# A change to a kernel

A Trainium2 kernel in raw Bass. Each change is traced through the code before it is run; then its result is given, and at the end why.

## The inputs

From the reference program:

~~~python
D_MODEL = 1024
BATCH = 1
SEQ = 256
DEPTH = 2
HEAD_DIM = 64
GROUP_W = D_MODEL // 4
MIX_W = 4 * GROUP_W
DIFF_HEADS = GROUP_W // HEAD_DIM
DIFF_QK_DIM = HEAD_DIM // 2
CONV_W = GROUP_W
CONV_KERNEL = 31
GMLP_HEADS = GROUP_W // HEAD_DIM
GMLP_W = GROUP_W
CHUNK = 128
FOX_HEADS = GROUP_W // HEAD_DIM
FOX_W = GROUP_W
D_FF = ((8 * D_MODEL // 3 + 127) // 128) * 128
Q_BLOCK = 128
N_MOD = 9
EPS = 1e-6
NEG_INF = -1e30
DIFF_Q0 = 0
DIFF_K0 = DIFF_Q0 + DIFF_HEADS * 2 * DIFF_QK_DIM
DIFF_V0 = DIFF_K0 + DIFF_HEADS * 2 * DIFF_QK_DIM
CONV0 = DIFF_V0 + DIFF_HEADS * HEAD_DIM
GMLP0 = CONV0 + 2 * CONV_W
FOX_Q0 = GMLP0 + 2 * GMLP_W
FOX_K0 = FOX_Q0 + FOX_W
FOX_V0 = FOX_K0 + FOX_W
FOX_F0 = FOX_V0 + FOX_W
IN_COLS = FOX_F0 + FOX_HEADS
HG_HEADS = 4
HG_DK = 128
HG_DV = 128
HG_WIDTH = HG_HEADS * HG_DK
HG_CHUNK = 64
AT_HEADS = 8
AT_KV_HEADS = 2
AT_HEAD_DIM = 64
AT_WIDTH = AT_HEADS * AT_HEAD_DIM
AT_KV_WIDTH = AT_KV_HEADS * AT_HEAD_DIM
WINDOW = 128
ATT_BLOCK = 128
def setup_inputs(seed=0):
    out = dict(first_inputs(seed))
    for name, value in second_inputs(seed + 1).items():
        if name != "x":
            out[name + "_2"] = value
    return out
def setup_inputs(seed=0):
    import zlib
    import numpy as np
    out = dict(_drawn_inputs(seed))
    spreads = {}
    factors = {'diff_qk_g': 5.321,
     'diff_out_g': 3.071,
     'conv_b': 4.621,
     'conv_norm_g': 3.65,
     'conv_norm_b': 8.0,
     'gmlp_norm_g': 7.01,
     'gmlp_norm_b': 8.0,
     'fox_qk_g': 8.0}
    for name, (base, spread) in spreads.items():
        noise = np.random.default_rng([zlib.crc32(name.encode()), seed]).standard_normal(out[name].shape)
        drawn = base * np.exp(spread * noise) if base else spread * noise
        out[name] = __import__('jax').numpy.asarray(drawn.astype(out[name].dtype))
    for name, factor in factors.items():
        out[name] = (out[name] * factor).astype(out[name].dtype)
    return out
~~~

## The kernel

This version passes the check below. Parts that the changes do not touch are left out, as marked.

~~~python
from contextlib import ExitStack
import concourse.bass as bass
from concourse import mybir
ALU = mybir.AluOpType
ACT = mybir.ActivationFunctionType
AX = mybir.AxisListType
F32 = mybir.dt.float32
F32R = mybir.dt.float32r
BF16 = mybir.dt.bfloat16
I32 = mybir.dt.int32
U8 = mybir.dt.uint8
P = 128
# ... lines 13 to 18 left out
PARTS = ("ffn", "mix", "ffn")
SUBS = 12
# ... lines 21 to 28 left out
def program(nc, x, c, ada_w, ada_b, norm_g, ffn1_w_in, ffn1_w_out, ffn2_w_in, ffn2_w_out, w_in, w_out,
# ... lines 30 to 34 left out
    S = x.shape[1]
    KC = D // P
    DFF = ffn1_w_out.shape[1]
    GROUPS = DFF // 256
    UNIT = 2048
    LOADED = 64
    CONVK = conv_w.shape[1]
    FFN_UNITS = 3 * GROUPS
    UNITS = {("ffn", 0): FFN_UNITS, ("ffn", 1): FFN_UNITS, ("mix", 0): 15, ("mix", 1): 27}
    NU = [sum(UNITS[(p, b)] for p in PARTS) for b in range(2)]
    assert all(n % 3 == 0 for n in NU) and S == 256 and D == 1024 and LAYERS == 2
    with ExitStack() as ctx:
# ... lines 47 to 49 left out
        raw = sb("raw", [P, 3, UNIT])
        whi = sb("whi", [P, 3, UNIT], F32R)
        wlo = sb("wlo", [P, 3, UNIT], F32R)
# ... lines 53 to 108 left out
        lasth, lastl = xh[:, 0:4, P:2 * P], xl[:, 0:4, P:2 * P]
# ... lines 110 to 161 left out
        ps = ctx.enter_context(nc.psum_tensor("ps", [P, 8, 512], F32))
        ACC, PVB, XT, HT, MB = 2, 5, 6, 6, 7
# ... lines 164 to 166 left out
        hi_done, lo_done, unit_used = sem("hi_done"), sem("lo_done"), sem("unit_used")
# ... lines 168 to 184 left out
        acc_done, h_ready, sq_ready, ysq_ready = sem("acc_done"), sem("h_ready"), sem("sq_ready"), sem("ysq_ready")
# ... lines 186 to 189 left out
        ht_done, hidh_ready, hid_ready = sem("ht_done"), sem("hidh_ready"), sem("hid_ready")
        tail_turned, tail_hidh, tail_hid = sem("tail_turned"), sem("tail_hidh"), sem("tail_hid")
# ... lines 192 to 203 left out
        def half4(w, l, half, at):
            v = w.rearrange("l (h c p) n -> (l h) p c n", c=4, p=P)
            return v[2 * l + half:2 * l + half + 1, :, :, bass.ds(at, 256)].rearrange("l p c n -> p (l c) n")
# ... lines 207 to 217 left out
        class Layer:
# ... lines 219 to 222 left out
            def unit(self, k, i=0):
                return self.u0 + k + 3 * i
# ... lines 225 to 228 left out
            def ffn(self, j):
                return 2 * (2 * self.b + self.l) + j // 2
# ... lines 231 to 234 left out
        def parts(blk):
            k = 0
            for j, kind in enumerate(PARTS):
                yield kind, j, k
                k += UNITS[(kind, blk)]
        LAST = [L.unit(k0 + UNITS[(kind, L.b)] - 1) for L in layers() for kind, _, k0 in parts(L.b)]
        def acc_ready(eng, n, a):
            if a:
                eng.wait_ge(unit_used, LAST[n] + 4)
            else:
                eng.wait_ge(acc_done, n + 1)
# ... lines 246 to 290 left out
        def _(sp):
# ... lines 292 to 298 left out
            def load(L, k, pieces, i=0):
                sp.wait_ge(lo_done, L.unit(k, i) + 1)
# ... lines 301 to 303 left out
            def whole(form, k, src):
                return [(form(raw, k % 3), src)]
# ... lines 306 to 312 left out
            for L in layers():
                for kind, j, k0 in parts(L.b):
                    n, l = L.sub(j), L.l
                    m = n + 1 if n < 5 else 0
                    if kind == "ffn":
# ... lines 318 to 324 left out
                        def gu(k, half, at, i=0):
                            t = as4(raw, k % 3)
                            load(L, k, [(t[:, :, 0:256], half4(wg, l, half, at)),
                                        (t[:, :, 256:512], half4(wu, l, half, at + ug))], i)
# ... lines 329 to 336 left out
                        def group(i, two=None, odd=0):
                            tiles = m and two is not None
                            gu(k0 + 2, 0, i * 256 + 256, i)
                            if n == 0 and two is None and i == 0:
# ... lines 341 to 346 left out
                            load(L, k0 + 4, whole(as2, k0 + 4, rows2(wd, l, i, GROUPS)), i)
                            if tiles:
                                tile_of(two, odd, 2)
                            if n == 0 and two is not None:
# ... lines 351 to 356 left out
                        if m:
# ... lines 358 to 361 left out
                            group(GROUPS - 2)
                        else:
                            with sp.Fori(0, GROUPS - 1) as i:
                                group(i)
                        load(L, k0 + FFN_UNITS - 1, whole(as2, k0 + FFN_UNITS - 1, rows2(wd, l, GROUPS - 1, GROUPS)))
# ... lines 367 to 375 left out
                    if L.b == 0:
                        for i, (name, col, form) in enumerate(ZU1):
                            k = k0 + i
                            if form == "F":
                                with nc.allow_non_contiguous_dma(reason="four columns of forget logits"):
                                    load(L, k, [(as8(raw, k % 3)[:, :, 0:4], cols8(w_in, l, col, 4))])
# ... lines 382 to 387 left out
                    else:
                        for i, (name, col, form) in enumerate(ZU2):
                            k = k0 + i
                            if form == "Q":
                                v = w_in_2.rearrange("l (c p) n -> l p c n", p=P)
                                d = as8(raw, k % 3).rearrange("p c (h g d) -> p c h g d", h=2, g=2)
# ... lines 394 to 404 left out
            for a in range(2):
                sp.wait_ge(h_ready, 4 * (SUBS - 1) + 2 * a + 2)
# ... lines 407 to 442 left out
        def _(pe):
# ... lines 444 to 451 left out
            def split_ready(L, k, i=0):
                pe.wait_ge(lo_done, L.unit(k, i) + 4)
            st = Steps(pe, pe_step)
            pe.drain().then_inc(unit_used, 3)
# ... lines 456 to 489 left out
                for q in range(4):
                    ins = pe.matmul(ps[:, XT + f, q * P:q * P + P],
                                    xs[:, a, 512 * f + q * P:512 * f + q * P + P], ident[:, :], is_transpose=True,
                                    start=(q == 0), stop=True, skip_group_check=True)
                ins.then_inc(xt_done, 1)
            def rest_x(n, a, f):
                pe.wait_ge(xh_ready, 4 * n + 2 * a + f + 1)
                pe.matmul(ps[:, XT + f, :], minus[:, :], xh[:, 4 * f:4 * f + 4, a * P:a * P + P], start=False, stop=True,
                          skip_group_check=True).then_inc(rest_done, 1)
            def ffn(L, n, j, k0):
                g0, h0, m = L.ffn(j) * GROUPS, L.ffn(j) * (GROUPS - 1), (n + 1 if n < 5 else 0)
                def gate_up(k, a, half):
                    wh, wl = as4(whi, k % 3), as4(wlo, k % 3)
                    t = slice(a * P, a * P + P)
                    for q in range(4):
                        kc = 4 * half + q
                        ins = tok3(ps[:, a, :], xh[:, kc, t], xl[:, kc, t], wh[:, q, :], wl[:, q, :],
                                   start=(kc == 0), stop=(kc == KC - 1))
                    return ins
                def gate_up_first(k, a, half, part):
                    wh, wl = as4(whi, k % 3), as4(wlo, k % 3)
# ... lines 511 to 516 stand in the diff
                            ins = pe.matmul(ps[:, a, :], xh[:, kc, t], wh[:, q, :], start=False, stop=False)
                        else:
                            ins = pe.matmul(ps[:, a, :], xl[:, kc, t], wh[:, q, :], start=False, stop=(kc == KC - 1))
                    return ins
                def turn_last(a):
                    pe.wait_ge(h32_ready, 2 * (g0 + GROUPS - 1) + a + 1)
                    for f in range(2):
                        ins = pe.transpose(ps[:, HT + a, f * P:f * P + P],
                                           hid32[:, a, f * P:f * P + P], ident[:, :])
                    ins.then_inc(tail_turned, 1)
                def turn_hid(g):
                    pe.wait_ge(h32_ready, 2 * (g0 + g) + 2)
                    for f in range(2):
                        for a in range(2):
                            ins = pe.transpose(ps[:, HT, f * S + a * P:f * S + a * P + P],
                                               hid32[:, a, f * P:f * P + P], ident[:, :])
                    ins.then_inc(ht_done, 1)
                def down(k, a, fs=(0, 1), last=False):
                    wh, wl = as2(whi, k % 3), as2(wlo, k % 3)
                    t = slice(a * P, a * P + P)
                    for f in fs:
                        ah, al = hidh[:, f, t], hidl[:, f, t]
                        if last:
                            ah, al = lasth[:, 2 * a + f, :], lastl[:, 2 * a + f, :]
                        for b in range(2):
                            ins = tok3(ps[:, ACC + 2 * a + b, :], ah, al,
                                       wh[:, f, 512 * b:512 * b + 512], wl[:, f, 512 * b:512 * b + 512],
                                       skip_group_check=True)
                    return ins
                def zero_sums():
                    for b in range(4):
                        pe.matmul(ps[:, ACC + b, :], zerow[:, :], zerow[:, 0:1].to_broadcast([P, 512]), start=True,
                                  stop=True, skip_group_check=True)
                if n == 0:
                    pe.wait_ge(consts_ready, 1)
# ... lines 552 to 573 stand in the diff
                gate_up_first(k0 + 1, 1, 1, 1).then_inc(unit_used, 1)
                if n == 0:
                    pe.wait_ge(setup_kept, 1)
                    zero_sums()
                def group(i, k, g, sums=None, last=False):
                    if not isinstance(i, int):
                        k, g = k0, i
                    ki = 0 if isinstance(i, int) else i
                    between = sums or (lambda q: None)
                    split_ready(L, k + 2, ki)
                    pe.wait_ge(h32_ready, 2 * (g0 + g) + 1)
                    gate_up(k + 2, 0, 0)
                    between(0)
                    pe.wait_ge(h32_ready, 2 * (g0 + g) + 2)
                    gate_up(k + 2, 1, 0).then_inc(unit_used, 1)
                    between(1)
                    turn_hid(g)
                    split_ready(L, k + 3, ki)
                    gate_up(k + 3, 0, 1).then_inc(gu_ready, 1)
                    between(2)
                    gate_up(k + 3, 1, 1).then_inc(unit_used, 1)
                    between(3)
                    split_ready(L, k + 4, ki)
                    pe.wait_ge(hid_ready, h0 + g + 1)
                    if last:
                        return
                    down(k + 4, 0)
                    between(4)
                    down(k + 4, 1).then_inc(unit_used, 1)
                    between(5)
                with pe.Fori(0, GROUPS - 3) as i:
                    group(i, None, None)
                k = k0 + 3 * (GROUPS - 3)
                group(0, k, GROUPS - 3, (lambda q: modulation(m, q)) if m else None)
                group(0, k + 3, GROUPS - 2, (lambda q: gate0(q) if q < 2 else None) if n == 0 else None, True)
                k += 7
                down(k, 0, (0,))
                turn_last(0)
                down(k, 0, (1,))
                if m:
                    pe.wait_ge(mod_read, SUMS[m] + 6)
                if n == 0:
                    pe.wait_ge(gate0_read, 2)
                turn_last(1)
                split_ready(L, k + 1)
                pe.wait_ge(tail_hid, 2 * L.ffn(j) + 1)
                down(k + 1, 0, last=True).then_inc(acc_done, 1)
                down(k, 1).then_inc(unit_used, 1)
                pe.wait_ge(tail_hid, 2 * L.ffn(j) + 2)
                down(k + 1, 1, last=True).then_inc(unit_used, 1)
            def scores(L, st, q, k, base, width, gates=False):
                out_of = [lambda h: sc0[:, h, :], lambda h: sc1[:, h, :]]
                if gates:
                    for b in range(3):
                        ins = pe.matmul(ps[:, 2 + b, :], zerow[:, :], zerow[:, 0:1].to_broadcast([P, 512]), start=True, stop=True,
                                        skip_group_check=True)
                    st(ins)
                last = None
                for r0 in sorted({base(h)[0] for h in range(4)}):
                    if last is not None:
                        st(last)
                    for h in range(4):
# ... lines 636 to 638 left out
                        for qb in range(2):
                            last = pe.matmul(out_of[qb](h), q[r0:r0 + width, ch, qb * P:qb * P + P],
                                             k(r0, width, ch)[:, 0:P * (qb + 1)], start=not gates, stop=True,
                                             skip_group_check=gates)
                if gates:
                    st(last)
                    for h in range(4):
                        for qb in range(2):
# ... lines 647 to 649 left out
                            last = pe.matmul(o, sel[0:4, h, 0:P], gcum[0:4, 1, 0:keys], start=False, stop=True,
                                             skip_group_check=True)
                last.then_inc(s["scores"], 1)
# ... lines 653 to 671 left out
            def token_unit(n, k0, i, a):
                wh, wl = as8(whi, (k0 + i) % 3), as8(wlo, (k0 + i) % 3)
# ... lines 674 to 679 left out
            def first_units(L, n, k0):
                turn_x(n, 0, 0)
                turn_x(n, 0, 1)
                rest_x(n, 0, 0)
                rest_x(n, 0, 1)
                split_ready(L, k0)
                token_unit(n, k0, 0, 0)
                split_ready(L, k0 + 1)
# ... lines 688 to 690 left out
                rest_x(n, 1, 0)
                rest_x(n, 1, 1)
                token_unit(n, k0, 0, 1).then_inc(unit_used, 1)
                token_unit(n, k0, 1, 1).then_inc(unit_used, 1)
            def unit_z(L, n, k0, i, form):
                k = k0 + i
                split_ready(L, k)
                pe.wait_ge(z_copied[L.b], L.l * NZ[L.b] + i - 1)
                wh, wl = as8(whi, k % 3), as8(wlo, k % 3)
# ... lines 700 to 714 left out
                ins.then_inc(unit_used, 1)
            def mix1(L, n, j, k0):
# ... lines 717 to 756 left out
                def branch(q, order):
                    wh, wl = as4(whi, (at + q) % 3), as4(wlo, (at + q) % 3)
                    split_ready(L, at + q)
                    for r, kcs in order:
                        for kc in kcs:
                            if q >= 2:
                                ah, al = xh[:, kc, :], xl[:, kc, :]
                            elif kc < 2:
# ... lines 765 to 771 left out
                    ins.then_inc(unit_used, 1)
                def project(u, a):
                    k = at + 4 + u
                    split_ready(L, k)
                    pe.wait_ge(s["mixed"], 4 * l + u + 1)
                    wh, wl = as2(whi, k % 3), as2(wlo, k % 3)
                    t = slice(a * P, a * P + P)
# ... lines 779 to 826 left out
                project(0, 1).then_inc(unit_used, 1)
                project(1, 0)
                project(1, 1).then_inc(unit_used, 1)
                project(2, 0)
                project(3, 0).then_inc(acc_done, 1)
                project(2, 1).then_inc(unit_used, 1)
                project(3, 1).then_inc(unit_used, 1)
            def mix0(L, n, j, k0):
# ... lines 835 to 847 left out
                def taps(first, last):
                    for d in range(first, last):
# ... lines 850 to 859 left out
                def project(e, a):
                    k, u = at + e, ORDER[e]
                    split_ready(L, k)
                    wh, wl = as2(whi, k % 3), as2(wlo, k % 3)
                    t = slice(a * P, a * P + P)
# ... lines 865 to 919 left out
                project(0, 1).then_inc(unit_used, 1)
                modulation(m, 1)
                project(1, 1).then_inc(unit_used, 1)
# ... lines 923 to 926 left out
                project(2, 1).then_inc(unit_used, 1)
                modulation(m, 4)
                pe.wait_ge(s["o"], seq(L, OUTS, 4))
                project(3, 0).then_inc(acc_done, 1)
                modulation(m, 5)
                project(3, 1).then_inc(unit_used, 1)
            for L in layers():
                for kind, j, k0 in parts(L.b):
                    (ffn if kind == "ffn" else mix1 if L.b else mix0)(L, L.sub(j), j, k0)
        @block.scalar
        def _(act):
# ... lines 938 to 955 left out
            def hi(L, k, i=0):
                act.wait_ge(raw_loaded[k % 3], LOADED * L.turn(k, i) + LOADED)
                act.wait_ge(unit_used, L.unit(k, i) + 1)
                if L.b == 0 and unit_form(L, k) == "F":
                    act.activation(as8(whi, k % 3)[:, :, 0:4], as8(raw, k % 3)[:, :, 0:4],
                                   ACT.Copy).then_inc(hi_done, 1)
                else:
                    act.activation(whi[:, k % 3, :], raw[:, k % 3, :], ACT.Copy).then_inc(hi_done, 1)
            def used(L, k, i=0):
                act.wait_ge(unit_used, L.unit(k, i) + 4)
            def square(n, a, f):
                act.wait_ge(h_ready, 4 * (n - 1) + 2 * a + f + 1)
                act.activation(junk[:, f, :], h[:, a, 512 * f:512 * f + 512], ACT.Square, scale=1.0 / 32,
                               accum_out=ssq[:, 2 * a + f:2 * a + f + 1]).then_inc(sq_ready, 1)
            def post_square(n, a, f, scale):
                if f == 0:
                    acc_ready(act, n, a)
                if a:
                    act.wait_ge(ysq_ready, 4 * (n - 6) + f + 1)
                    if n < SUBS - 1:
                        act.wait_ge(sq_ready, 4 * (n + 1) + f + 1)
                act.activation(junk[:, f, :], ps[:, ACC + 2 * a + f, :], ACT.Square, scale=scale,
                               accum_out=psq[:, 2 * a + f:2 * a + f + 1]).then_inc(ysq_ready, 1)
            def upper_x(n, a, f):
                act.wait_ge(xt_done, 4 * n + 2 * a + f + 1)
                act.activation(xh[:, 4 * f:4 * f + 4, a * P:a * P + P],
                               ps[:, XT + f, :].rearrange("p (c t) -> p c t", c=4), ACT.Copy).then_inc(xh_ready, 1)
            def lower_x(n, a, f):
                act.wait_ge(rest_done, 4 * n + 2 * a + f + 1)
                act.activation(xl[:, 4 * f:4 * f + 4, a * P:a * P + P],
                               ps[:, XT + f, :].rearrange("p (c t) -> p c t", c=4), ACT.Copy).then_inc(x_ready, 1)
            def boundary(n, L, k0):
                post = n - 1 if n > 6 else None
                scale = 1.0 / 32 if (n - 1) % 3 == 1 else 1.0 / 16
                if post is not None:
                    post_square(post, 0, 0, scale)
                    post_square(post, 0, 1, scale)
                if n == SUBS:
                    post_square(post, 1, 0, scale)
                    post_square(post, 1, 1, scale)
                    return
                square(n, 0, 0)
                square(n, 0, 1)
# ... lines 999 to 1006 stand in the diff
                    lower_x(n, 0, 0)
                    lower_x(n, 0, 1)
                    square(n, 1, 0)
                    square(n, 1, 1)
                elif post is None:
                    lower_x(n, 0, 0)
                    square(n, 1, 0)
                    upper_x(n, 0, 1)
                    square(n, 1, 1)
                    lower_x(n, 0, 1)
                else:
                    lower_x(n, 0, 0)
                    upper_x(n, 0, 1)
                    square(n, 1, 0)
                    lower_x(n, 0, 1)
                    square(n, 1, 1)
                hi(L, k0 + 2)
                upper_x(n, 1, 0)
                if PARTS[n % 3] == "mix":
# ... lines 1026 to 1064 left out
            def ffn(L, n, j, k0):
                g0, h0, m = L.ffn(j) * GROUPS, L.ffn(j) * (GROUPS - 1), (n + 1 if n < 5 else 0)
                def sigmoid(g, a, k=0, i=0):
                    if a:
                        act.wait_ge(unit_used, L.unit(k, i) + 4)
                    else:
                        act.wait_ge(gu_ready, g0 + g + 1)
                    act.activation(sig[:, a, :], ps[:, a, 0:256], ACT.Sigmoid).then_inc(sig_ready, 1)
                def upper(g):
                    act.wait_ge(ht_done, h0 + g + 1)
                    act.activation(hidh[:, :, :].rearrange("p f t -> p (f t)"), ps[:, HT, :],
                                   ACT.Copy).then_inc(hidh_ready, 1)
                def upper_last(a):
                    act.wait_ge(tail_turned, 2 * L.ffn(j) + a + 1)
                    act.activation(lasth[:, 2 * a:2 * a + 2, :],
                                   ps[:, HT + a, 0:S].rearrange("p (c t) -> p c t", c=2),
                                   ACT.Copy).then_inc(tail_hidh, 1)
                if n == 0:
                    hi(L, k0 + 2)
                sigmoid(0, 0)
                sigmoid(0, 1, k0 + 1)
                hi(L, k0 + 3)
                with act.Fori(0, GROUPS - 3) as i:
# ... lines 1088 to 1090 left out
                    sigmoid(i + 1, 0)
                    sigmoid(i + 1, 1, k0 + 3, i)
                    hi(L, k0 + 6, i)
                g = GROUPS - 3
# ... lines 1095 to 1101 left out
                sigmoid(g + 1, 0)
                sigmoid(g + 1, 1, k + 3)
# ... lines 1104 to 1106 left out
                if m:
                    summed(m, 4)
                    summed(m, 5)
                hi(L, k + 7)
                if n == 0:
                    gate0(0)
                    gate0(1)
                upper(g + 1)
                hi(L, k + 8)
# ... lines 1116 to 1127 stand in the diff
                st(act.activation(y, ms, ACT.Ln, bias=epsc[:, 0:1]))
                act.activation(y, y, ACT.Exp, scale=-0.5).then_inc(y_ready, 1)
            def copied(L, i):
                act.wait_ge(z_copied[L.b], L.l * NZ[L.b] + i + 1)
            def softmax(L, a, tile, sink=False):
                act.wait_ge(s["nmax"], seq(L, ROUNDS, a + 1))
                for qb in range(2):
                    for h in range(4):
                        seg = tile[:, h, P:3 * P] if qb else tile[:, h, 0:P]
                        c = 4 * qb + h
# ... lines 1138 to 1148 left out
            def mix1(L, n, j, k0):
# ... lines 1150 to 1161 left out
                def mixed(half):
                    act.wait_ge(s["branch"], 2 * l + half + 1)
                    c = 4 - 4 * half
                    for p in range(2):
                        act.activation(xo(c + 2 * p, c + 2 * p + 2), u8h[half][:, 512 * p:512 * p + 512],
# ... lines 1167 to 1347 left out
            for L in layers():
                for kind, j, k0 in parts(L.b):
# ... lines 1350 to 1352 left out
                    (ffn if kind == "ffn" else mix1 if L.b else mix0)(L, n, j, k0)
            boundary(SUBS, None, 0)
        @block.vector
        def _(dve):
            tt, ts, stt = dve.tensor_tensor, dve.tensor_scalar, dve.scalar_tensor_tensor
            st = Steps(dve, dve_step)
            dve.drain().then_inc(lo_done, 3)
# ... lines 1360 to 1385 left out
            def ada_first(ks):
                for k in ks:
# ... lines 1388 to 1392 left out
                    for c in [slice(0, 2048)] if k < KC - 1 else [slice(512 * q, 512 * q + 512) for q in (2, 3, 0, 1)]:
# ... lines 1394 to 1407 left out
            def setup_sums():
# ... lines 1409 to 1415 left out
                tt(lbt[:, 0, :], b0, lbt[:, 4, :], ALU.subtract)
                tt(lbt[:, 1, :], b1, lbt[:, 4, :], ALU.subtract).then_inc(s["lam"], 1)
# ... lines 1418 to 1423 left out
            def setup_bounds():
                dve.wait_ge(act_setup, 2)
                tt(lbt[:, 4, :], lbt[:, 2, :], lbt[:, 3, :], ALU.add).then_inc(s["lam"], 1)
                for l in range(LAYERS):
                    st(tt(lamb[:, 8 + l:9 + l], lamb[:, 4 + 2 * l:5 + 2 * l], lamb[:, 5 + 2 * l:6 + 2 * l], ALU.subtract))
                    st(ts(lamb[:, 8 + l:9 + l], lamb[:, 8 + l:9 + l], LAM_INIT[l], None, ALU.add))
            def setup_logs():
                dve.wait_ge(act_setup, 3)
                tt(la[:, 1, :], lbt[:, 1, :], lbt[:, 5, :], ALU.subtract)
                tt(l1[:, 1, :], lbt[:, 0, :], lbt[:, 5, :], ALU.subtract).then_inc(dconsts_ready, 1)
            def level_masks(part):
                gt, xi = nrm[:, 1, 0:P], nrm[:, 2, 0:P].bitcast(I32)
                xf, ge = nrm[:, 2, P:2 * P], nrm[:, 1, P:2 * P]
                if part == 0:
                    dve.wait_ge(consts2_ready, 1)
                    ts(gt, dist[:, 0:P], 0.0, None, ALU.is_lt)
                    st(tt(xi, iot2[:, 0:P], iot2[:, P:2 * P], ALU.bitwise_xor))
                    st(dve.tensor_copy(xf, xi))
                    st(ts(hmask[:, 0, :], xf, 0.0, None, ALU.is_equal))
                    st(tt(xf, xf, gt, ALU.mult))
                for n in ((1,), (2, 3, 4), (5, 6, 7))[part]:
# ... lines 1445 to 1456 stand in the diff
                    a = [as8(t, k % 3)[:, :, 0:4] for t in (wlo, raw, whi)]
                else:
                    a = [t[:, k % 3, :] for t in (wlo, raw, whi)]
                tt(a[0], a[1], a[2].bitcast(F32), ALU.subtract).then_inc(lo_done, 1)
            def used(L, k, i=0):
                dve.wait_ge(unit_used, L.unit(k, i) + 4)
            def newton(st, e, ms, y, t, r):
                dve.wait_ge(y_ready, e + 1)
# ... lines 1465 to 1468 left out
            def residual(n, a, f):
                if f == 0:
                    acc_ready(dve, n, a)
                o = ps[:, accb(n, a) + f, :]
                d = h[:, a, 512 * f:512 * f + 512]
                st(tt(rtmp[:, f, :], o, gate[:, n % 2, 512 * f:512 * f + 512], ALU.mult))
                tt(d, d, rtmp[:, f, :], ALU.add).then_inc(h_ready, 1)
            def post_scaled(n, a, f):
                dve.wait_ge(ysq_ready, 4 * (n - 6) + 2 * a + f + 1)
                if a:
                    dve.wait_ge(h_ready, 4 * n + f + 1)
                st(tt(rtmp[:, f, :], ps[:, ACC + 2 * a + f, :], gate[:, n % 2, 512 * f:512 * f + 512], ALU.mult))
            def post_root(n, a):
                return root(pstat[:, a, :], psq[:, 2 * a:2 * a + 1], psq[:, 2 * a + 1:2 * a + 2],
                            EPS if n % 3 == 1 else 4 * EPS)
            def post_residual(n, a, f, y):
                d = h[:, a, 512 * f:512 * f + 512]
                stt(d, rtmp[:, f, :], y, d, ALU.mult, ALU.add).then_inc(h_ready, 1)
            def finish(n, a):
                if n < 6:
                    residual(n, a, 0)
                    residual(n, a, 1)
                else:
                    post_scaled(n, a, 0)
                    post_scaled(n, a, 1)
                    y = post_root(n, a)
                    post_residual(n, a, 0, y)
                    post_residual(n, a, 1, y)
            def norm_root(n, a):
                dve.wait_ge(sq_ready, 4 * n + 2 * a + 2)
                root(rstat[:, a, :], ssq[:, 2 * a:2 * a + 1], ssq[:, 2 * a + 1:2 * a + 2], EPS)
            def gained(n, a, f):
                c = slice(512 * f, 512 * f + 512)
                return tt(xs[:, a, c], h[:, a, c], gain[:, c], ALU.mult)
            def scale_x(n, a, f):
                o = xs[:, a, 512 * f:512 * f + 512]
                c = slice(512 * f, 512 * f + 512)
                r = rstat[:, a, 1:2]
                if n < 6:
                    if f:
                        st(gained(n, a, f))
                    stt(o, o, r, shift[:, c], ALU.mult, ALU.add).then_inc(xs_ready, 1)
                else:
                    dve.wait_ge(gain_loaded, 16 * (n + 1))
                    stt(o, h[:, a, c], r, gain[:, c], ALU.mult, ALU.mult).then_inc(xs_ready, 1)
            def boundary(n, L, k0):
                finish(n - 1, 0)
                if n == SUBS:
                    finish(n - 1, 1)
                    return
                if n < 6:
                    dve.wait_ge(mod_read, SUMS[n] + 6)
                    gained(n, 0, 0)
                else:
                    dve.wait_ge(gate_loaded, 16 * (n - 5))
# ... lines 1524 to 1533 stand in the diff
                norm_root(n, 1)
                scale_x(n, 1, 0)
                scale_x(n, 1, 1)
            def summed(m, q):
                dve.wait_ge(mod_summed, SUMS[m] + q + 1 if m else q - 1)
                if q == 2:
                    dve.wait_ge(gain_loaded, 16 * (m + 1))
                c = slice(512 * (q - 2), 512 * (q - 2) + 512)
# ... lines 1542 to 1568 left out
                stt(accg, adag, condT[:, 2, bass.ds(k, 1)], accg, ALU.mult, ALU.add).then_inc(adag_used, 1)
            def ffn(L, n, j, k0):
                g0, h0, m = L.ffn(j) * GROUPS, L.ffn(j) * (GROUPS - 1), (n + 1 if n < 5 else 0)
                def product(g, a):
                    dve.wait_ge(sig_ready, 2 * (g0 + g) + (a + 1))
                    tt(prod[:, a, :], ps[:, a, 0:256], sig[:, a, :], ALU.mult).then_inc(prod_ready, 1)
                    dve.wait_ge(prod_ready, 2 * (g0 + g) + (a + 1))
                    tt(hid32[:, a, :], prod[:, a, :], ps[:, a, 256:512], ALU.mult).then_inc(h32_ready, 1)
                def lower(g):
                    dve.wait_ge(hidh_ready, h0 + g + 1)
                    tt(hidl[:, :, :].rearrange("p f t -> p (f t)"), ps[:, HT, :],
                       hidh[:, :, :].bitcast(F32).rearrange("p f t -> p (f t)"), ALU.subtract).then_inc(hid_ready, 1)
                def lower_last(a):
                    dve.wait_ge(tail_hidh, 2 * L.ffn(j) + a + 1)
                    c = slice(2 * a, 2 * a + 2)
                    tt(lastl[:, c, :], ps[:, HT + a, 0:S].rearrange("p (c t) -> p c t", c=2),
                       lasth[:, c, :].bitcast(F32), ALU.subtract).then_inc(tail_hid, 1)
                lo(L, k0 + 2)
                product(0, 0)
                product(0, 1)
                lo(L, k0 + 3)
                def group(i, two=None, odd=0):
                    tiles = m and two is not None
                    lo(L, k0 + 4, i)
                    if tiles:
                        ada(m, 3 * odd, two)
                    lower(i)
                    lo(L, k0 + 5, i)
                    product(i + 1, 0)
                    if tiles:
                        ada(m, 3 * odd + 1, two)
                    product(i + 1, 1)
# ... lines 1601 to 1603 left out
                    if n == 0 and two is not None:
# ... lines 1605 to 1609 left out
                else:
                    with dve.Fori(0, GROUPS - 3) as i:
                        group(i)
                g = GROUPS - 3
# ... lines 1614 to 1619 left out
                product(g + 1, 0)
                if m:
                    summed(m, 2)
                product(g + 1, 1)
# ... lines 1624 to 1628 left out
                if n == 6:
                    level_masks(1)
                lo(L, k + 7)
                lower(g + 1)
                if n == 0:
                    setup_bounds()
                if n == 6:
                    level_masks(2)
                lo(L, k + 8)
                if n == 0:
                    setup_logs()
                product(g + 2, 0)
                product(g + 2, 1)
                lower_last(0)
# ... lines 1643 to 1652 stand in the diff
                dve.wait_ge(z_copied[L.b], L.l * NZ[L.b] + i + 1)
            def logits(L, st, a, tile, mask, scale, g=None):
                dve.wait_ge(s["scores"], seq(L, ROUNDS, a + 1))
                stt(tile[:, :, 0:P], sc0, scale, mask[:, 0:P].unsqueeze(1).to_broadcast([P, 4, P]), ALU.mult, ALU.add)
                stt(tile[:, :, P:3 * P], sc1, scale, mask[:, P:3 * P].unsqueeze(1).to_broadcast([P, 4, 2 * P]),
                    ALU.mult, ALU.add).then_inc(s["scores_read"], 1)
                dve.wait_ge(s["scores_read"], seq(L, ROUNDS, a + 1))
                if g is not None:
                    for h in range(4):
# ... lines 1662 to 1665 left out
                if g is not None:
# ... lines 1667 to 1669 left out
                    tt(sinke[:, :].rearrange("p (b h) -> p b h", b=2), sk, m2, ALU.subtract)
                ts(nmx[:, :], mx[:, :], -1.0, None, ALU.mult).then_inc(s["nmax"], 1)
            def sums_of(L, st, a, g=None):
                dve.wait_ge(s["probs"], seq(L, ROUNDS, a + 1))
                if g is not None:
# ... lines 1675 to 1680 left out
            def rest_out(L, n, c0, c1, src):
                dve.wait_ge(s["outh"], seq(L, OUTS, n))
                tt(xl[:, c0:c1, :].rearrange("p c t -> p (c t)"), src,
                   xh[:, c0:c1, :].bitcast(F32).rearrange("p c t -> p (c t)"), ALU.subtract).then_inc(s["o"], 1)
# ... lines 1685 to 1693 left out
            def mix1(L, n, j, k0):
# ... lines 1695 to 1701 left out
                def spans(n):
# ... lines 1703 to 1706 left out
                    tt(e[:, :, 0:w], hc[:, :, 0:w], hc[:, :, b - 1:b].to_broadcast([P, 1024 // (2 * b), w]),
                       ALU.subtract).then_inc(s["ld"], 1)
# ... lines 1709 to 1734 left out
                def mixed(half):
                    c = 4 - 4 * half
                    for p in range(2):
                        dve.wait_ge(s["mixh"], 4 * l + 2 * half + p + 1)
                        o = slice(c + 2 * p, c + 2 * p + 2)
                        tt(xl[:, o, :].rearrange("p c t -> p (c t)"), u8h[half][:, 512 * p:512 * p + 512],
                           xh[:, o, :].bitcast(F32).rearrange("p c t -> p (c t)"), ALU.subtract).then_inc(s["mixed"], 1)
# ... lines 1742 to 1749 left out
                st(stt(u8h[1], hf, 0.0, u8h[0], ALU.min, ALU.subtract))
                tt(u8h[0], u8h[1], hf, ALU.subtract).then_inc(s["hz1"], 1)
                dve.wait_ge(s["hz1"], l + 1)
                for h in range(4):
                    seg = slice(h * S, h * S + S)
                    ts(HF[:, h, :], u8h[1][:, seg], l1[:, l, h:h + 1], la[:, l, h:h + 1], ALU.add, ALU.max)
                    ins = ts(sq8h[0][:, seg], u8h[1][:, seg], l1[:, l, h:h + 1], la[:, l, h:h + 1], ALU.add,
                             ALU.subtract)
# ... lines 1758 to 1762 left out
                for b in range(8):
                    seg = slice((b % 2) * P, (b % 2) * P + P)
# ... lines 1765 to 1810 left out
                tt(hidl[:, :, :].rearrange("p f t -> p (f t)"), ps[:, 5, :],
                   hidh[:, :, :].bitcast(F32).rearrange("p f t -> p (f t)"), ALU.subtract).then_inc(s["o"], 1)
# ... lines 1813 to 1841 left out
            def mix0(L, n, j, k0):
                l, m = L.l, n + 1
                ca2 = zt["ca"].rearrange("p (c t) -> p c t", c=2)
                def tiles(first, last):
                    for q in range(first, last):
# ... lines 1847 to 1874 left out
                mm, y, tmp, half = (lnr[:, i, :] for i in range(4))
                st(ts(mm, lnmv[:, :, 1], EPS, None, ALU.add))
                ts(y.bitcast(I32), mm.bitcast(I32), -0.5, MAGIC, ALU.mult, ALU.add)
                st(ts(half, mm, -0.5, None, ALU.mult))
                for _ in range(3):
                    st(tt(tmp, y, y, ALU.mult))
                    st(tt(tmp, tmp, half, ALU.mult))
                    st(stt(y, tmp, 1.5, y, ALU.add, ALU.mult))
                for b in range(2):
                    ins = ts(v[:, b, :], v[:, b, :], lnmv[:, b, 0:1], y[:, b:b + 1], ALU.subtract, ALU.mult)
# ... lines 1885 to 1894 left out
                st(stt(f, f, 0.0, w, ALU.min, ALU.subtract))
# ... lines 1896 to 1933 left out
                tt(s0f, s0f, s1f, ALU.subtract).then_inc(s["pnorm"], 1)
# ... lines 1935 to 1975 left out
            for L in layers():
                for kind, j, k0 in parts(L.b):
# ... lines 1978 to 1980 left out
                    (ffn if kind == "ffn" else mix1 if L.b else mix0)(L, n, j, k0)
            boundary(SUBS, None, 0)
        @block.gpsimd
        def _(pool):
# ... lines 1985 to 2040 left out
            for n in range(SUBS - 1):
# ... lines 2042 to 2069 left out
~~~

## The check

Each version is built for the chip and then run in the instruction-level simulator with its race detector on. The run must end, and the outputs must be finite and agree with the reference within bounds. A version can fail by a data race, a semaphore race, a deadlock, NaN or inf, wrong values, a read of memory that it has not written, or a refusal by the build. The simulator fills memory that was never written with NaN and refuses most reads of bytes that still belong to an earlier tile. The race detector takes semaphore waits and drains, with what follows from them, as order. Queue order serves between TensorE's matmuls and transposes, except in the row-tile case below; on another engine it does not order a compute instruction's write after an earlier compute instruction's read, whatever the distance. It also counts as data races, when nothing orders them, two engines on one PSUM bank and 32-partition quadrant, reads included; two matmuls from different row tiles of one tiling mode into one bank and quadrant; and two Pool instructions in which different Q7 cores both read or both write the same 16 partitions, the cores being counted from each operand's start partition. A wait on an engine's compute instruction covers its earlier compute instructions. Most reads of SBUF or PSUM bytes last written under another tensor's name are refused, padding included.

## Change 1, to the kernel above

~~~diff
--- before.py
+++ after.py
@@ -511,6 +511,8 @@
                     t = slice(a * P, a * P + P)
                     pe.wait_ge((xh_ready, x_ready)[part], 4 * n + 2 * a + half + 1)
                     for q in range(4):
+                        if part == 0 and q == 1:
+                            rest_x(n, a, half)
                         kc = 4 * half + q
                         if part == 0:
                             pe.matmul(ps[:, a, :], xh[:, kc, t], wl[:, q, :], start=(kc == 0), stop=False)
@@ -552,22 +554,18 @@
                     pe.wait_ge(minus_ready, 1)
                 turn_x(n, 0, 0)
                 split_ready(L, k0)
-                rest_x(n, 0, 0)
                 gate_up_first(k0, 0, 0, 0)
                 turn_x(n, 0, 1)
                 gate_up_first(k0, 0, 0, 1)
-                rest_x(n, 0, 1)
                 split_ready(L, k0 + 1)
                 gate_up_first(k0 + 1, 0, 1, 0)
                 gate_up_first(k0 + 1, 0, 1, 1).then_inc(gu_ready, 1)
                 turn_x(n, 1, 0)
                 if n:
                     zero_sums()
-                rest_x(n, 1, 0)
                 gate_up_first(k0, 1, 0, 0)
                 turn_x(n, 1, 1)
                 gate_up_first(k0, 1, 0, 1).then_inc(unit_used, 1)
-                rest_x(n, 1, 1)
                 if n == 0:
                     turn_setup()
                 gate_up_first(k0 + 1, 1, 1, 0)
@@ -999,8 +997,7 @@
                 if post is not None:
                     post_square(post, 1, 0, scale)
                     post_square(post, 1, 1, scale)
-                if PARTS[(n - 1) % 3] != "ffn":
-                    hi(L, k0 + 1)
+                hi(L, k0 + 1)
                 upper_x(n, 0, 0)
                 if PARTS[n % 3] == "mix":
                     upper_x(n, 0, 1)
@@ -1116,12 +1113,10 @@
                 if n == 0:
                     setup_log()
                 sigmoid(g + 2, 0)
-                if n < SUBS - 1:
-                    hi(L, k + 9)
                 sigmoid(g + 2, 1, k + 6)
                 upper_last(0)
                 if n < SUBS - 1:
-                    hi(L, k + 10)
+                    hi(L, k + 9)
                 upper_last(1)
             def rs(st, e, y, ms):
                 act.wait_ge(ms_ready, e + 1)
@@ -1445,12 +1440,6 @@
                     b = 1 << (n - 1)
                     st(ts(ge, xf, float(b), None, ALU.is_ge))
                     st(stt(hmask[:, n, :], xf, float(2 * b), ge, ALU.is_lt, ALU.mult))
-            def lo_part(L, k, part):
-                c = slice(1024 * part, 1024 * part + 1024)
-                dve.wait_ge(hi_done, L.unit(k) + 1)
-                ins = tt(wlo[:, k % 3, c], raw[:, k % 3, c], whi[:, k % 3, c].bitcast(F32), ALU.subtract)
-                if part:
-                    ins.then_inc(lo_done, 1)
             def lo(L, k, i=0):
                 dve.wait_ge(hi_done, L.unit(k, i) + 1)
                 if L.b == 0 and unit_form(L, k) == "F":
@@ -1524,10 +1513,7 @@
                 norm_root(n, 0)
                 scale_x(n, 0, 0)
                 scale_x(n, 0, 1)
-                if PARTS[(n - 1) % 3] != "ffn":
-                    lo(L, k0 + 1)
-                elif n < 7:
-                    lo_part(L, k0 + 1, 1)
+                lo(L, k0 + 1)
                 finish(n - 1, 1)
                 if n < 6:
                     gained(n, 1, 0)
@@ -1643,10 +1629,6 @@
                 if n < SUBS - 1:
                     lo(L, k + 9)
                 lower_last(1)
-                if n < SUBS - 1:
-                    lo_part(L, k + 10, 0)
-                    if n > 5:
-                        lo_part(L, k + 10, 1)
                 if n == 0:
                     dve.wait_ge(gate0_read, 2)
             def copied(L, i):
~~~

### Trace

1. Hunks, in order.
 - PE `gate_up_first`: calls `rest_x(n, a, half)` after its q=0 pair when part is 0. Touches PSUM bank 6+half and `rest_done`.
 - PE ffn opening: four explicit `rest_x` calls removed.
 - ACT `boundary`: `hi(L, k0 + 1)` becomes unconditional (`whi`, `hi_done`).
 - ACT ffn tail: `hi(L, k + 10)` removed; `hi(L, k + 9)` moves from before `sigmoid(g + 2, 1, ...)` to between the two `upper_last` calls.
 - DVE: `lo_part` removed.
 - DVE `boundary`: full `lo(L, k0 + 1)` always (`wlo`, `lo_done`).
 - DVE ffn tail: `lo_part(L, k + 10, ...)` removed.

2. Count of `rest_x`. `gate_up_first` runs with part 0 four times, in the order (a,half) = (0,0), (0,1), (1,0), (1,1). Each issues `rest_x` once at q=1. `rest_done` reaches 4n+1, 4n+2, 4n+3, 4n+4, which is what `lower_x` waits for as `4 * n + 2 * a + f + 1`. mix keeps its own calls in `first_units`. The counts agree.

3. Does the inserted matmul break an accumulation? It writes bank 6+half with `start=False`. The open gate/up sum is in bank a, 0 or 1. The PSUM page of the Trainium skill limits the clearing of bits to a start matmul's own bank and quadrants, and this one clears none. Bank 6+half holds bits set by the fp32 transposes of `turn_x`, so the product with `minus` is added. A `turn_x` already stands inside the open bank-0 group, between part 0 and part 1 of its half 0, and `rest_x` carries `skip_group_check`. `ins` is not overwritten, because the return value of `rest_x` is dropped. Legal and correct.

4. Does bank 6+half collide with ACT? `rest_x` waits `xh_ready >= 4n+2a+f+1`, so `upper_x` has finished reading. `lower_x` reads only after `rest_done`. Bank 6 is overwritten by `turn_x(n, 1, 0)` after PE waited for `x_ready` 4n+1 in part 1 of (0,0). Bank 7 is overwritten by `turn_x(n, 1, 1)` after `x_ready` 4n+2 in part 1 of (0,1). Both lower reads are covered. The first `turn_hid` into bank 6 follows `x_ready` 4n+4.

5. Can `turn_setup()` at n=0 destroy bank 7? It now runs after `turn_x(0, 1, 1)` and before `rest_x(0, 1, 1)`. Its body is left out. What is printed after it is `pe.wait_ge(setup_kept, 1)` and then `zero_sums()`, which writes banks 2 to 5. For n>0 the zeroing is earlier and has no such wait. That suits setup results held in the ACC banks until kept, not in bank 7. No printed line shows bank 7 in it, so nothing is found, though this is not closed in full.

6. Deadlock on the opening of ffn: `rest_x(n, 0, 1)` now stands behind `split_ready(L, k0 + 1)`, that is `lo_done >= U+4`. Does `lo(k0+1)` depend on that `rest_x`? On ACT, `hi(L, k0 + 1)` precedes `upper_x(n, 0, 0)`, and so precedes every `lower_x` of n. On DVE, `lo(L, k0 + 1)` follows `scale_x(n, 0, 1)`, which needs `sq_ready` 4n+2, posted by ACT before `hi`. Neither needs `rest_done`. In the ffn orders ACT runs `lower_x(n, 0, 0)` first; its `rest_x` needs only `split_ready(L, k0)` and `xh_ready` 4n+1. Then `square(n, 1, 0)` waits for `finish(n-1, 1)`, which follows `lo(k0+1)` on DVE and has no later PE dependency. No cycle for n>=1. For n=0 the ACT lines that start the first units are left out, so their order cannot be read.

7. `hi(k0+1)` in the boundary: it waits `unit_used >= U+1`. With the initial 3 this means units through U-3 are used, which is the previous part's second-last unit. After an ffn that is `down(k, 1).then_inc(unit_used, 1)`. PE reaches it after `tail_hid` 2j+1, from `lower_last(0)`, with no need of the boundary. For n>=8, `post_square(post, 1, ...)` runs before this `hi` and waits for `unit_used` LAST+4. PE reaches that after `tail_hid` 2j+2 without anything from the boundary. ACT has issued `upper_last(1)` and DVE `lower_last(1)` by then.

8. Unit numbers in the ffn tail. PE has k = k0+3(GROUPS-3), so k+7 = k0+3·GROUPS-2 and k+8 is the last unit. Then k+9 is the next part's first unit and k+10 its second. Removed k+10 and added k0+1 are the same global unit; across layers or blocks `NU % 3 == 0` keeps the slot. Each unit again gets one `hi_done` and one `lo_done`. Formerly the boundary did part 1 for n<7 and the tail did both parts for n>5, one increment in each case. After mix the condition was already true. At n=SUBS both boundaries return earlier, so no extra unit is made.

9. Moved `hi(k+9)`: it waits for use of unit k+6, the same value `U(k+6)+4` as `sigmoid(g + 2, 1, k + 6)` before it. It now stands after `upper_last(0)`, which waits for `tail_turned` 2j+1 from PE's `turn_last(0)`. That needs `h32_ready` from `product(g+2, 0)`, fed by `sigmoid(g+2, 0)`. DVE's `lo(L, k + 9)` stands after `lower_last(0)`, before `lower_last(1)`. ACT's `hi(k+9)` needs nothing from `lower_last(1)`. No cycle.

10. Does removing the waits of `hi(k+10)` and `lo_part` uncover a race? `upper_last(1)` writes `xh[:, 2:4, P:2P]`. The last earlier PE readers are in `gate_up(k+6, 1, 1)`, covered by the sigmoid wait on `unit_used`. `lower_last(1)` writes the matching `xl` behind `tail_hidh`, hence behind the same wait. The boundary's first reads of ACC go through `acc_ready`. `finish(n-1, 0)` reads banks 2 and 3 after `acc_done`, while PE goes on in banks 4 and 5.

11. Split buffers. The `whi` slot write is behind `unit_used` for U-3, whose PE reads followed its `lo_done`, so DVE's earlier read of that slot is also covered. `wlo` follows `hi_done`. SP refills `raw` after `lo_done`. Whole-unit `lo` writes all 2048 columns, or the four of form F, matching `hi`.

12. Does SP starve a boundary wait? `lo(k0+1)` now follows the waits on `gate_loaded` and `gain_loaded` at n=7, 9, 10. SP's load of k0+4 needs `lo(k0+1)`. Earlier loads up to k0+3 need only lo through k0, done in the previous tail. Where the gain and gate loads are issued is left out. At n=8 and 11 the full `lo(k0+1)` already stands behind these waits; a gain load for n placed after k0+4 would have stopped those boundaries too. No fault is found.

13. Weighing. Counts, slots, banks and wait chains all close. The riskiest new placement is `rest_x(n, 0, 1)` behind `split_ready(L, k0 + 1)`, closed for n>=1 by ACT's `hi(L, k0 + 1)` before `upper_x(n, 0, 0)`. What remains is unseen n=0 startup order, with a stall or a spoiled bank 7 as the possible faults. The forecast is a pass, with less overlap at the part boundaries.

Verdict before the run: it passes the check (chance of passing: 90 in 100).

### Result

The version passed the check. It also gave the right result on a Trainium2 chip.

## Why change 1 passed

A near version deadlocked:

~~~text
DeadlockException: Deadlock detected!
simulate(): machine quiescent with 56 timeline(s) still parked — deadlock:
  core 0 I-11651: parked on SemWait { wait: SyncWait { sync_type: semaphore, id: 162, ant_name: Some("tail_hidh"), wait_mode: sem_ge_imm, wait_value: Some(1), wait_reg: None }, receive_overhead_ns: 7 }
  core 0 I-14520: parked on SemWait { wait: SyncWait { sync_type: semaphore, id: 148, ant_name: Some("xs_ready"), wait_mode: sem_ge_imm, wait_value: Some(8), wait_reg: None }, receive_overhead_ns: 8 }
[cut]
~~~

From that version to this one (the hunks that bear on the fault; 9 others are left out):

~~~diff
--- before.py
+++ after.py
@@ -499,8 +499,8 @@
             def ffn(L, n, j, k0):
                 g0, h0, m = L.ffn(j) * GROUPS, L.ffn(j) * (GROUPS - 1), (n + 1 if n < 5 else 0)
-                def gate_up(k, a, half, qs=range(4)):
+                def gate_up(k, a, half):
                     wh, wl = as4(whi, k % 3), as4(wlo, k % 3)
                     t = slice(a * P, a * P + P)
-                    for q in qs:
+                    for q in range(4):
                         kc = 4 * half + q
                         ins = tok3(ps[:, a, :], xh[:, kc, t], xl[:, kc, t], wh[:, q, :], wl[:, q, :],
@@ -591,6 +589,4 @@
                     split_ready(L, k + 3, ki)
                     gate_up(k + 3, 0, 1).then_inc(gu_ready, 1)
-                    if last:
-                        return
                     between(2)
                     gate_up(k + 3, 1, 1).then_inc(unit_used, 1)
@@ -598,4 +594,6 @@
                     split_ready(L, k + 4, ki)
                     pe.wait_ge(hid_ready, h0 + g + 1)
+                    if last:
+                        return
                     down(k + 4, 0)
                     between(4)
@@ -608,14 +606,7 @@
                 group(0, k + 3, GROUPS - 2, (lambda q: gate0(q) if q < 2 else None) if n == 0 else None, True)
                 k += 7
-                split_ready(L, k)
-                pe.wait_ge(hid_ready, h0 + GROUPS - 1)
-                down(k, 0)
+                down(k, 0, (0,))
                 turn_last(0)
-                gate_up(k - 1, 1, 1, range(2))
-                split_ready(L, k + 1)
-                pe.wait_ge(tail_hid, 2 * L.ffn(j) + 1)
-                down(k + 1, 0, last=True).then_inc(acc_done, 1)
-                gate_up(k - 1, 1, 1, range(2, 4)).then_inc(unit_used, 1)
-                down(k, 1).then_inc(unit_used, 1)
+                down(k, 0, (1,))
                 if m:
                     pe.wait_ge(mod_read, SUMS[m] + 6)
@@ -623,4 +614,8 @@
                     pe.wait_ge(gate0_read, 2)
                 turn_last(1)
+                split_ready(L, k + 1)
+                pe.wait_ge(tail_hid, 2 * L.ffn(j) + 1)
+                down(k + 1, 0, last=True).then_inc(acc_done, 1)
+                down(k, 1).then_inc(unit_used, 1)
                 pe.wait_ge(tail_hid, 2 * L.ffn(j) + 2)
                 down(k + 1, 1, last=True).then_inc(unit_used, 1)
@@ -1122,18 +1114,9 @@
                     setup_log()
                 sigmoid(g + 2, 0)
+                sigmoid(g + 2, 1, k + 6)
+                upper_last(0)
                 if n < SUBS - 1:
                     hi(L, k + 9)
-                upper_last(0)
-                if n > 5:
-                    post_square(n, 0, 0, 1.0 / 16)
-                    post_square(n, 0, 1, 1.0 / 16)
-                    sigmoid(g + 2, 1, k + 6)
-                else:
-                    square(n + 1, 0, 0)
-                    sigmoid(g + 2, 1, k + 6)
-                    square(n + 1, 0, 1)
                 upper_last(1)
-                if n < SUBS - 1:
-                    hi(L, k + 10)
             def rs(st, e, y, ms):
                 act.wait_ge(ms_ready, e + 1)
@@ -1656,9 +1625,9 @@
                     setup_logs()
                 product(g + 2, 0)
-                lower_last(L.ffn(j), 0)
+                product(g + 2, 1)
+                lower_last(0)
                 if n < SUBS - 1:
                     lo(L, k + 9)
-                finish_head(n, 0)
-                product(g + 2, 1)
+                lower_last(1)
                 if n == 0:
                     dve.wait_ge(gate0_read, 2)
~~~

The ffn tail could most easily have locked up. ACT's `hi(L, k + 9)` waits for `unit_used` to cover unit k+6.

In the near version `hi(L, k + 9)` stood before `upper_last(0)`. PE posted unit k+6 only at `gate_up(k - 1, 1, 1, range(2, 4)).then_inc(unit_used, 1)`, behind `pe.wait_ge(tail_hid, 2 * L.ffn(j) + 1)`. `tail_hid` comes from DVE's `lower_last`, which waits for `tail_hidh` from `upper_last(0)`, and that was queued behind the `hi`. At n=0 the awaited value is 2*0+0+1 = 1, as I-11651 shows. The `xs_ready` 8 wait is likely downstream; the message does not name the pair.

This version breaks the cycle on PE. PE runs `gate_up(k + 3, 1, 1).then_inc(unit_used, 1)` (unit k+6 in tail numbering) before any tail wait. ACT also runs `upper_last(0)` before `hi(L, k + 9)`, but that alone would not break the cycle, because `sigmoid(g + 2, 1, k + 6)` stands before `upper_last(0)` and waits for the same `unit_used` value. In the starting kernel `hi(L, k + 9)` also preceded `upper_last(0)`; the early PE increment protected it. The rule is in-order queues plus the printed waits: code and message.

The moved `rest_x` holds because it adds to bank 6 or 7 only, and the Trainium skill's PSUM page lets a matmul without the first-of-group flag clear no bits. `x_ready` guards each later overwrite.

The trace in hindsight. Steps 8 and 9 decided it with step 3: unit numbers, the tail chain and the bank of `rest_x`.

Step 7 is false in "For n>=8": `post = n - 1 if n > 6` starts at n=7. Steps 7 and 9 are false in "2j+1", and step 7 in "2j+2": the code has `2 * L.ffn(j) + 1` and `+ 2`, so at n=2 (j=2, `L.ffn(j)` = 1) the values are 3 and 4, not 5 and 6. Step 10 is false in "readers are in `gate_up(k+6, 1, 1)`": that reads kc 4 to 7; kc 2 and 3 are last read in the half-0 pass on unit k+5, which the same wait also covers.

Steps 5, 6 and 12 rested on left-out lines; the pass settles their n=0 and loading doubts in the simulator.

To carry over. When a split such as `hi` is moved past a tail step, or PE's last use of a unit is moved past a wait, follow the `unit_used` value it needs back through PE, DVE and ACT queue order to see that no link stands behind the waiter.
